# A change to a kernel

A Trainium2 kernel in Tile. Each change is traced through the code before it is run; then its result is given, and at the end why.

## The inputs

From the reference program:

~~~python
D_MODEL = 1024
BATCH = 1
SEQ = 1024
DEPTH = 1
D_CONV = D_MODEL
CONV_WIDTH = 3
N_HEADS = 16
HEAD_DIM = 64
D_ATTN = N_HEADS * HEAD_DIM
ATTN_PATTERNS = ((128, 1), (512, 4), (2048, 16))
QB = 128
IN_COLS = 4 * D_CONV + 4 * D_ATTN + 2 * D_MODEL
EPS = 1e-6
kernel_name = "hybrid_gated_shortconv_dilated_alibi_attn"
_drawn_inputs = setup_inputs
def setup_inputs(seed: int = 0) -> dict:
    key = jax.random.key(seed)
    ks = jax.random.split(key, 10)
    f32 = jnp.float32
    x = jax.random.normal(ks[0], (BATCH, SEQ, D_MODEL), f32)
    norm_g = 1.0 + 0.02 * jax.random.normal(ks[1], (DEPTH, D_MODEL), f32)
    w_in = jax.random.normal(ks[2], (DEPTH, D_MODEL, IN_COLS), f32) * D_MODEL ** -0.5
    b_merge = 0.01 * jax.random.normal(ks[3], (DEPTH, 2 * D_MODEL), f32)
    conv_w = jax.random.normal(ks[4], (DEPTH, CONV_WIDTH, D_CONV), f32) * CONV_WIDTH ** -0.5
    w_out_conv = jax.random.normal(ks[5], (DEPTH, D_CONV, D_MODEL), f32) * D_CONV ** -0.5
    w_out_attn = jax.random.normal(ks[6], (DEPTH, D_ATTN, D_MODEL), f32) * D_ATTN ** -0.5
    w_o = jax.random.normal(ks[7], (DEPTH, D_MODEL, D_MODEL), f32) * D_MODEL ** -0.5
    final_g = 1.0 + 0.02 * jax.random.normal(ks[8], (D_MODEL,), f32)
    return {"x": x, "norm_g": norm_g, "w_in": w_in, "b_merge": b_merge,
            "conv_w": conv_w, "w_out_conv": w_out_conv, "w_out_attn": w_out_attn,
            "w_o": w_o, "final_g": final_g}
def setup_inputs(seed=0):
    import zlib
    import numpy as np
    out = dict(_drawn_inputs(seed))
    spreads = {}
    factors = {'norm_g': 3.994, 'b_merge': 29.547, 'final_g': 8.952}
    for name, (base, spread) in spreads.items():
        noise = np.random.default_rng([zlib.crc32(name.encode()), seed]).standard_normal(out[name].shape)
        drawn = base * np.exp(spread * noise) if base else spread * noise
        out[name] = __import__('jax').numpy.asarray(drawn.astype(out[name].dtype))
    for name, factor in factors.items():
        out[name] = (out[name] * factor).astype(out[name].dtype)
    return out
~~~

## The kernel

This version passes the check below.

~~~python
import math
from contextlib import ExitStack
import numpy as np
import concourse.bass as bass
import concourse.tile as tile
from concourse import mybir
from concourse.masks import make_identity
from concourse._compat import with_exitstack
F32 = mybir.dt.float32
F32R = mybir.dt.float32r
AF = mybir.ActivationFunctionType
OP = mybir.AluOpType
PSUM = bass.MemoryType.PSUM
DRAM = bass.MemoryType.DRAM
P = 128
S = 1024
D = 1024
NK = D // P
NH = 16
ACTP = 5
ACTL = 3
WARM = 6
WARM2 = 8
WARM3 = 12
HD = 64
NP = NH // 2
NB = S // P
EPS = 1e-6
BIG = 1e30
SLOPES = [float(np.exp2(np.float32(-8.0 * (i + 1) / NH))) for i in range(NH)]
def f(ap):
    return ap.bitcast(F32)
@with_exitstack
def layer(ctx, tc, x, norm_g, w_blk, w_v, b_merge, conv_w, w_conv, w_attn, w_o, final_g, tab, sel_in, selb_in, out):
    nc = tc.nc
    ctx.enter_context(nc.allow_low_precision("float32 operands are split exactly into float32r pairs"))
    const = ctx.enter_context(tc.tile_pool(name="const", bufs=1, reuse_waits="tile"))
    wr = ctx.enter_context(tc.tile_pool(name="wr", bufs=4, reuse_waits="tile"))
    small = ctx.enter_context(tc.tile_pool(name="small", bufs=4, reuse_waits="tile"))
    dram = ctx.enter_context(tc.tile_pool(name="dram", bufs=1, space=DRAM))
    ps = ctx.enter_context(tc.tile_pool(name="ps", bufs=1, space=PSUM))
    ident = const.tile([P, P], F32, name="ident")
    make_identity(nc, ident)
    one = const.tile([P, 1], F32, name="one")
    nc.vector.memset(one, 1.0)
    nc.scalar.activation(one, one, AF.Sqrt)
    bm = const.tile([P, 16], F32, name="bm")
    nc.gpsimd.dma_start(bm, b_merge)
    cw = const.tile([P, NK, 3], F32, name="cw")
    nc.gpsimd.dma_start(cw, conv_w)
    v_dram = dram.tile([NP, P, NB * 256], F32, name="v_dram")
    o_dram = dram.tile([NP, P, S], F32, name="o_dram")
    m_dram = dram.tile([NK, P, S], F32, name="m_dram")
    r_dram = dram.tile([NP, 32, P], F32, name="r_dram")
    z_dram = dram.tile([NK, P, S], F32, name="z_dram")
    y_dram = dram.tile([2, NK, P, S], F32, name="y_dram")
    g_dram = dram.tile([2, NK, P, S], F32, name="g_dram")
    qk_dram = dram.tile([NP, 4, P, S], F32, name="qk_dram")
    turn = {}
    def bank(first=0, n=8):
        i = turn[first, n] = (turn.get((first, n), -1) + 1) % n
        return ps.tile([P, 512], F32, tag=f"bank{first + i}", name="bank")
    def split(hi, lo, src, eng=None):
        nc.scalar.copy(hi, src)
        (eng or nc.vector).tensor_sub(lo, src, f(hi))
    def load_w(src, eng=None, after=None):
        raw = wr.tile([P, NK, P], F32, tag="raw", name="raw")
        if after is not None:
            nc.vector.tensor_copy(raw[:, 0, 0:1], after)
        nc.sync.dma_start(raw, src)
        hi = wp.tile([P, NK, P], F32R, name="w_hi")
        lo = wp.tile([P, NK, P], F32R, name="w_lo")
        split(hi, lo, raw, eng)
        return hi, lo
    def mm3(pt, w, m, h):
        whi, wlo = w
        t = slice(h * 512, h * 512 + 512)
        for k, (mhi, mlo) in enumerate(m):
            nc.tensor.matmul(pt, whi[:, k, :], mhi[:, t], start=(k == 0), stop=False)
            nc.tensor.matmul(pt, whi[:, k, :], mlo[:, t], start=False, stop=False)
            nc.tensor.matmul(pt, wlo[:, k, :], mhi[:, t], start=False, stop=(k == NK - 1))
    def rstd_of(ss, y):
        a = small.tile([P, 1], F32, name="rs_a")
        nc.vector.tensor_scalar(a, ss, 1.0 / D, EPS, op0=OP.mult, op1=OP.add)
        r = small.tile([P, 1], F32, name="rs_r")
        nc.scalar.activation(r, a, AF.Sqrt)
        y0 = small.tile([P, 1], F32, name="rs_y")
        nc.vector.reciprocal(y0, r)
        t = small.tile([P, 1], F32, name="rs_t")
        nc.vector.scalar_tensor_tensor(t, y0, y0, a, op0=OP.mult, op1=OP.mult)
        nc.vector.tensor_scalar(y, t, -3.0, y0, op0=OP.add, op1=OP.mult)
    u_cm = tc.tile_pool(name="upool", bufs=1, side="right", reuse_waits="tile")
    upool = u_cm.__enter__()
    H = NK // 2
    def pair_of(pool, name):
        return (pool.tile([P, H, 512], F32R, name=f"{name}_hi", bufs=1), pool.tile([P, H, 512], F32R, name=f"{name}_lo", bufs=1))
    ub = {n: pair_of(upool, n) for n in ("b11", "b21", "b22", "t1", "t2", "t3", "t4")}
    with tc.tile_pool(name="p0", bufs=2, reuse_waits="tile") as p0:
        gb = p0.tile([P, D], F32, name="gb", bufs=1)
        xt = {}
        def load_x(i):
            xt[i] = p0.tile([P, D], F32, name="xt", bufs=3)
            nc.sync.dma_start(xt[i], x[i * P:(i + 1) * P, :])
        def piece(c, d, kh):
            raw = wr.tile([P, 2, 512], F32, tag="raw", name="raw")
            k = 4 * d + 2 * kh
            nc.sync.dma_start(raw, w_v[c, :, k:k + 2, :])
            return raw
        def operand(raw, eng=None):
            hi = p0.tile([P, 2, 512], F32R, name="v_hi", bufs=4)
            lo = p0.tile([P, 2, 512], F32R, name="v_lo", bufs=4)
            split(hi, lo, raw, eng)
            return hi, lo
        nc.scalar.dma_start(gb[0:1], norm_g)
        ones = const.tile([1, P], F32, name="ones")
        nc.vector.memset(ones, -0.5)
        def warm(n):
            pt = bank(5, 1)
            for _ in range(n):
                nc.tensor.transpose(pt[:, :P], ident, ident)
        load_x(0)
        raws = [piece(0, 0, 0), piece(0, 0, 1)]
        load_x(1)
        raws += [piece(0, 1, 0), piece(0, 1, 1)]
        load_x(2)
        warm(WARM)
        for h in range(2):
            pt = bank(6, 2)
            nc.tensor.matmul(pt, ones, gb[0:1, h * 512:h * 512 + 512], start=True, stop=True)
            nc.scalar.copy(gb[:, h * 512:h * 512 + 512], pt)
        warm(WARM2)
        def normed(t):
            if t + 3 < NB:
                load_x(t + 3)
            sq = p0.tile([P, D], mybir.dt.bfloat16, name="sq", bufs=1)
            ss = small.tile([P, 1], F32, name="ss")
            nc.scalar.activation(sq, xt[t], AF.Square, accum_out=ss)
            rs = small.tile([P, 1], F32, name="rs")
            rstd_of(ss, rs)
            xs = xt[t]
            cut = 512 if t == 0 else D
            for g in range(2):
                gs = slice(g * 512, g * 512 + cut)
                if g * 512 % cut == 0:
                    nc.vector.scalar_tensor_tensor(xs[:, gs], xt[t][:, gs], rs, gb[:, gs], op0=OP.mult, op1=OP.mult)
                pt = bank(6, 2).rearrange("p (k q) -> p k q", k=4)
                for k in range(4):
                    nc.tensor.transpose(pt[:, k, :], xs[:, (4 * g + k) * P:(4 * g + k + 1) * P], ident)
                yield pt
        def into(n, j, src, eng=None):
            tt = slice(j * P, (j + 1) * P)
            split(ub[n][0][:, :, tt], ub[n][1][:, :, tt], src, eng)
        def sums(j):
            c12 = p0.tile([P, H, P], F32, name="c12", bufs=1)
            t1, t2, t4 = (p0.tile([P, H, P], F32, name="ts", bufs=2) for _ in range(3))
            for n, pt in enumerate(normed(H + j)):
                if n == 0:
                    nc.vector.tensor_sub(t1, pt, c1[j][:, 0])
                    nc.scalar.copy(c12, pt)
                    into("t1", j, t1)
                else:
                    into("b22", j, pt)
                    nc.vector.tensor_sub(t2, pt, t1)
                    nc.vector.tensor_sub(c12, pt, c12)
            into("t2", j, t2)
            into("t3", j, c12)
            nc.vector.tensor_sub(t4, c1[j][:, 1], t2)
            into("t4", j, t4)
        def prod(pt, n, j, kh, op, first=False):
            tt = slice(j * P, (j + 1) * P)
            bhi, blo = ub[n]
            hi, lo = op
            for i in range(2):
                k = 2 * kh + i
                more = dict(skip_group_check=not first)
                nc.tensor.matmul(pt, bhi[:, k, tt], hi[:, i, :], start=first and k == 0, stop=False, **more)
                nc.tensor.matmul(pt, bhi[:, k, tt], lo[:, i, :], start=False, stop=False, **more)
                nc.tensor.matmul(pt, blo[:, k, tt], hi[:, i, :], start=False, stop=k == H - 1, **more)
        def emit(c, t, v):
            v2 = p0.tile([P, 8, 2, HD], F32R, name="v2", bufs=2)
            split(v2[:, :, 0, :], v2[:, :, 1, :], v.rearrange("p (h d) -> p h d", h=8))
            nc.sync.dma_start(
                v_dram[4 * c:4 * c + 4, :, t * 256:(t + 1) * 256].rearrange("n p e -> p n e"),
                f(v2).rearrange("p (n a) s d -> p n (a s d)", n=4))
        def added(c, t, pt, v):
            vc = p0.tile([P, 512], F32, name="vc")
            nc.vector.tensor_add(vc, pt, v)
            emit(c, t, vc)
        chain = [ps.tile([P, 512], F32, tag=f"bank{j}", name="bank") for j in range(H)]
        x1, a1, c1 = [], [], []
        def first(j):
            c1.append(p0.tile([P, 2, H, P], F32, name="c1", bufs=4))
            for n, pt in enumerate(normed(j)):
                into(("b11", "b21")[n], j, pt)
                nc.scalar.copy(c1[j][:, n], pt)
        def early(j):
            for kh in range(2):
                prod(chain[j], "b11", j, kh, a1[kh], first=True)
            x1.append(p0.tile([P, 512], F32, name="keep1", bufs=2))
            nc.scalar.copy(x1[j], chain[j])
            pt = bank(4, 2)
            for kh in range(2):
                prod(pt, "b21", j, kh, a1[2 + kh], first=True)
            added(0, j, pt, x1[j])
        first(0)
        warm(WARM3)
        a1 += [operand(raws[0]), operand(raws[1])]
        first(1)
        a1 += [operand(raws[2]), operand(raws[3])]
        early(0)
        first(2)
        early(1)
        first(3)
        early(2)
        sums(0)
        early(3)
        sums(1)
        sum_ = []
        for kh in range(2):
            r1, r2 = piece(1, 0, kh), piece(1, 1, kh)
            nc.vector.tensor_add(r1, r1, r2)
            sum_.append(r1)
        s1 = [operand(r) for r in sum_]
        for kh in range(2):
            nc.vector.tensor_sub(sum_[kh], sum_[kh], piece(0, 0, kh))
        s2 = [operand(r) for r in sum_]
        sums(2)
        def product(n, pts, ops, first=False):
            for j in range(H):
                for kh in range(2):
                    prod(pts[j], n, j, kh, ops[kh], first)
        side, x5, u2 = [], [], []
        for j in range(H):
            side.append(ps.tile([P, 512], F32, tag=f"bank{4 + j}", name="bank"))
            for kh in range(2):
                prod(side[j], "t1", j, kh, s1[kh], first=True)
            x5.append(p0.tile([P, 2, 512], F32, tag="c1", name="keep5", bufs=4)[:, 0])
            nc.scalar.copy(x5[j], side[j])
            for kh in range(2):
                prod(chain[j], "t2", j, kh, s2[kh])
            if j % 2 == 0:
                two = p0.tile([P, 2, 512], F32, tag="xt", name="keep2", bufs=3)
            u2.append(two[:, j % 2])
            nc.scalar.copy(u2[j], chain[j])
            if j == 0:
                sums(3)
        for kh in range(2):
            nc.vector.tensor_sub(sum_[kh], piece(0, 1, kh), sum_[kh])
        product("b22", side, [operand(r) for r in sum_])
        for j in range(H):
            added(0, H + j, side[j], u2[j])
        ops = []
        for kh in range(2):
            r1, r2 = piece(0, 0, kh), piece(1, 0, kh)
            nc.vector.tensor_sub(r1, r1, r2)
            ops.append(operand(r1))
        product("t3", chain, ops)
        for j in range(H):
            added(1, H + j, chain[j], x5[j])
        product("t4", chain, [operand(piece(1, 1, kh)) for kh in range(2)])
        for j in range(H):
            emit(1, j, chain[j])
    T1, T2 = slice(0, 512), slice(512, 1024)
    pa_cm = tc.tile_pool(name="pa", bufs=2, side="right", reuse_waits="tile")
    pa = pa_cm.__enter__()
    pc_cm = tc.tile_pool(name="pc", bufs=1, reuse_waits="tile")
    pc = pc_cm.__enter__()
    def sec(c1, c2):
        raw = [wr.tile([P, NK, P], F32, name="raw") for _ in range(2)]
        for r, c in zip(raw, (c1, c2)):
            nc.sync.dma_start(r, w_blk[c])
        a11, a12, a21, a22 = raw[0][:, :H], raw[0][:, H:], raw[1][:, :H], raw[1][:, H:]
        sm = {n: pa.tile([P, H, P], F32, name=n, bufs=1) for n in ("s1", "s2", "s3", "s4")}
        nc.vector.tensor_add(sm["s1"], a21, a22)
        nc.vector.tensor_sub(sm["s2"], sm["s1"], a11)
        nc.vector.tensor_sub(sm["s3"], a11, a21)
        nc.vector.tensor_sub(sm["s4"], a12, sm["s2"])
        def prod(pt, a, b, first=False):
            hi = pa.tile([P, H, P], F32R, name="a_hi", bufs=3)
            lo = pa.tile([P, H, P], F32R, name="a_lo", bufs=3)
            split(hi, lo, a)
            mhi, mlo = ub[b]
            for k in range(H):
                more = dict(skip_group_check=not first)
                nc.tensor.matmul(pt, hi[:, k], mhi[:, k], start=first and k == 0, stop=False, **more)
                nc.tensor.matmul(pt, hi[:, k], mlo[:, k], start=False, stop=False, **more)
                nc.tensor.matmul(pt, lo[:, k], mhi[:, k], start=False, stop=k == H - 1, **more)
        def keep(name, pt):
            v = pa.tile([P, 512], F32, name=name)
            nc.scalar.copy(v, pt)
            return v
        def added(pt, v):
            o = pa.tile([P, 512], F32, name="sec_o", bufs=3)
            nc.vector.tensor_add(o, pt, v)
            return o
        chain = bank()
        prod(chain, a11, "b11", first=True)
        x1 = keep("x1", chain)
        own = bank()
        prod(own, a12, "b21", first=True)
        yield 0, T1, added(own, x1)
        side = bank()
        prod(side, sm["s1"], "t1", first=True)
        x5 = keep("x5", side)
        prod(chain, sm["s2"], "t2")
        u2 = keep("u2", chain)
        prod(side, sm["s4"], "b22")
        yield 0, T2, added(side, u2)
        prod(chain, sm["s3"], "t3")
        yield 1, T2, added(chain, x5)
        prod(chain, a22, "t4")
        yield 1, T1, chain
    def out_tile():
        return pa.tile([P, 512], F32, name="sg")
    for p in range(0, NP, 2):
        for s_ in range(2):
            for i, t, v in sec(32 + 8 * s_ + p, 33 + 8 * s_ + p):
                hi = pc.tile([P, 512], F32R, name="qk_hi", bufs=1)
                lo = pc.tile([P, 512], F32R, name="qk_lo", bufs=1)
                if s_ == 0:
                    nc.scalar.mul(hi, v, -0.125)
                    nc.vector.scalar_tensor_tensor(lo, v, -0.125, f(hi), op0=OP.mult, op1=OP.subtract)
                else:
                    split(hi, lo, v)
                nc.sync.dma_start(qk_dram[p + i, 2 * s_, :, t], f(hi))
                nc.sync.dma_start(qk_dram[p + i, 2 * s_ + 1, :, t], f(lo))
    for c in range(0, NK, 2):
        xc = pc.tile([P, 2, S], F32, name="xc", bufs=1)
        uu = pc.tile([P, 2, 2 + S], F32, name="uu", bufs=1)
        nc.gpsimd.memset(uu[:, :, 0:2], 0.0)
        for i, t, v in sec(c, c + 1):
            nc.scalar.copy(xc[:, i, t], v)
        for i, t, v in sec(16 + c, 17 + c):
            nc.vector.tensor_mul(uu[:, i, 2 + t.start:2 + t.stop], v, xc[:, i, t])
        cv = xc
        for i in range(2):
            w3 = cw[:, c + i]
            nc.scalar.mul(cv[:, i], uu[:, i, 2:2 + S], w3[:, 2:3])
            for j in (1, 0):
                nc.vector.scalar_tensor_tensor(cv[:, i], uu[:, i, j:j + S], w3[:, j:j + 1], cv[:, i], op0=OP.mult, op1=OP.add)
        for i, t, v in sec(8 + c, 9 + c):
            nc.vector.tensor_mul(cv[:, i, t], v, cv[:, i, t])
        for i, t, v in sec(24 + c, 25 + c):
            sg = out_tile()
            nc.scalar.activation(sg, v, AF.Sigmoid)
            nc.vector.tensor_mul(sg, v, sg)
            nc.vector.tensor_mul(sg, sg, cv[:, i, t])
            hi = pc.tile([P, 512], F32R, name="qk_hi", bufs=1)
            lo = pc.tile([P, 512], F32R, name="qk_lo", bufs=1)
            split(hi, lo, sg, nc.gpsimd)
            nc.sync.dma_start(y_dram[0, c + i, :, t], f(hi))
            nc.sync.dma_start(y_dram[1, c + i, :, t], f(lo))
    pc_cm.__exit__(None, None, None)
    at0 = ctx.enter_context(ExitStack())
    ap0 = at0.enter_context(tc.tile_pool(name="at0", bufs=1, reuse_waits="tile"))
    tb = ap0.tile([P, 2, S], F32, name="tb")
    nc.sync.dma_start(tb, tab)
    q2, kh, kl, bias = {}, {}, {}, {}
    def load_qk(hd, pool):
        p, a = divmod(hd, 2)
        n = slice(64 * a, 64 * a + 64)
        for dst, name, src in ((q2, "q2", (0, 1)), (kh, "kh", (2, 2)), (kl, "kl", (3, 3))):
            d = dst[hd] = pool.tile([P, S], F32R, name=name, bufs=1)
            for j in range(2):
                nc.sync.dma_start(f(d[64 * j:64 * j + 64]), qk_dram[p, src[j], n, :])
        bias[hd] = ap0.tile([P, S], F32, name="bias", bufs=2)
        if hd == 0:
            nc.vector.scalar_tensor_tensor(bias[hd], tb[:, 0, :], SLOPES[hd], tb[:, 1, :], op0=OP.mult, op1=OP.add)
        else:
            nc.gpsimd.tensor_scalar(bias[hd], tb[:, 0, :], SLOPES[hd], None, op0=OP.mult)
            nc.gpsimd.tensor_add(bias[hd], bias[hd], tb[:, 1, :])
    load_qk(0, ap0)
    CH = {1: [256], 2: [256], 3: [384], 4: [512], 5: [384, 256], 6: [512, 256], 7: [512, 384], 8: [512, 512]}
    den, pools = {}, []
    def scores(hd, b):
        p, a = divmod(hd, 2)
        if p not in den:
            den[p] = small.tile([P, 2, NB], F32, name="den", bufs=3)
        nk = (b + 1) * P
        prs[hd, b] = pr = (ap0 if b < 4 else pools[b - 4]).tile([P, 512 if b == 2 else nk], F32, name=f"pr{b}", bufs=2 if b >= 4 else 1)
        nm = None
        c0 = 0
        for n in CH[b + 1]:
            sc = bank(0, 2)
            qs = q2[hd][:, b * P:(b + 1) * P]
            nc.tensor.matmul(sc[:, :n], qs, kh[hd][:, c0:c0 + n], start=True, stop=False)
            nc.tensor.matmul(sc[:, :n], qs, kl[hd][:, c0:c0 + n], start=False, stop=True)
            m = min(n, nk - c0)
            off = S - nk + c0
            nm2 = small.tile([P, 1], F32, name="nm", bufs=6)
            nc.vector.tensor_tensor_reduce(
                pr[:, c0:c0 + m], sc[:, :m], bias[hd][:, off:off + m], 1.0,
                3.0e38 if nm is None else nm, OP.add, OP.min, nm2)
            nm = nm2
            c0 += n
            if c0 < nk:
                yield
        nc.scalar.activation(pr[:, :nk], pr[:, :nk], AF.Exp, bias=nm, scale=-1.0, accum_out=den[p][:, a, b:b + 1])
        yield
    HALVES = [(0, 1) if hd < NH - 1 else (1, 0) for hd in range(NH)]
    prs = {}
    START = (1, 6)
    for c in range(0, NK, 2):
        for i, t, v in sec(48 + c, 49 + c):
            sg = out_tile()
            nc.scalar.activation(sg, v, AF.Sigmoid)
            nc.vector.tensor_mul(sg, v, sg)
            nc.sync.dma_start(z_dram[c + i, :, t], sg)
    for s_ in range(2):
        for c in range(0, NK, 2):
            if (s_, c) == START:
                for b in range(4):
                    list(scores(0, b))
            for i, t, v in sec(56 + 8 * s_ + c, 57 + 8 * s_ + c):
                sg = out_tile()
                b = 8 * s_ + c + i
                nc.scalar.activation(sg, v, AF.Sigmoid, bias=bm[:, b:b + 1])
                nc.sync.dma_start(g_dram[s_, c + i, :, t], sg)
    pa_cm.__exit__(None, None, None)
    u_cm.__exit__(None, None, None)
    wp = ctx.enter_context(tc.tile_pool(name="wp", bufs=2, side="right", reuse_waits="tile"))
    y_cm = tc.tile_pool(name="yp", bufs=1, side="right", reuse_waits="tile")
    yp = y_cm.__enter__()
    ghi = yp.tile([P, NK, S], F32R, name="ghi")
    glo = yp.tile([P, NK, S], F32R, name="glo")
    wk_cm = tc.tile_pool(name="wkb", bufs=1, side="right", reuse_waits="tile")
    work = wk_cm.__enter__()
    wc = {}
    def conv_out(c, h, pool, banks=(7, 1)):
        if h == 0:
            gc = wr.tile([P, S], F32, tag="raw", name="raw")
            nc.sync.dma_start(gc, g_dram[0, c])
            wc[c] = load_w(w_conv[c], nc.gpsimd, den[0][:, 1, 0:1] if c == 0 else None), gc
        w, gc = wc[c]
        t = slice(h * 512, h * 512 + 512)
        py = bank(*banks)
        for k in range(NK):
            nc.tensor.matmul(py, w[0][:, k, :], ghi[:, k, t], start=(k == 0), stop=False)
            nc.tensor.matmul(py, w[0][:, k, :], glo[:, k, t], start=False, stop=False)
            nc.tensor.matmul(py, w[1][:, k, :], ghi[:, k, t], start=False, stop=(k == NK - 1))
            yield
        sg = pool.tile([P, 512], F32, tag="otmp", name="sg", bufs=1 if pool is not work else 3)
        nc.vector.tensor_mul(sg, py, gc[:, t])
        nc.sync.dma_start(m_dram[c, :, t], sg)
    ap1 = at0.enter_context(tc.tile_pool(name="at1", bufs=1, reuse_waits="tile"))
    am = {}
    def load_act(c, hi, lo):
        nc.sync.dma_start(f(hi), z_dram[c])
        nc.sync.dma_start(f(lo), o_dram[c])
        for h in range(2):
            t = slice(h * 512, h * 512 + 512)
            act = work.tile([P, 512], F32, tag="otmp", name="act", bufs=3)
            eng = nc.gpsimd if c < ACTP else nc.vector
            eng.tensor_mul(act, f(hi[:, t]), f(lo[:, t]))
            split(hi[:, t], lo[:, t], act, nc.gpsimd if c < ACTL else nc.vector)
        am[c] = hi, lo
    def act_tiles(*where):
        return [pool.tile([P, S], F32R, tag=tag, name=f"a_{tag}", bufs=bufs) for pool, tag, bufs in where]
    with (tc.tile_pool(name="atl", bufs=2, reuse_waits="tile") as atl, tc.tile_pool(name="atm", bufs=2, reuse_waits="tile") as atm,
          tc.tile_pool(name="atn", bufs=2, reuse_waits="tile") as atn, tc.tile_pool(name="at", bufs=2, reuse_waits="tile") as at):
        pools.extend((atm, atm, atn, atl))
        vp = {}
        sel = atl.tile([P, P], F32R, name="sel", bufs=1)
        sel_raw = wr.tile([P, S], F32, tag="raw", name="raw")
        nc.gpsimd.dma_start(sel_raw[:, :P], sel_in)
        nc.scalar.copy(sel, sel_raw[:, :P])
        rrows = [at.tile([P, S], F32R, name=f"rrow{i}", bufs=1) for i in range(1)]
        for rows in rrows:
            nc.gpsimd.memset(f(rows), 0.0)
        def load_v(hd):
            p, a = divmod(hd, 2)
            vp[hd] = at.tile([P, NB, P], F32R, name="vp")
            nc.sync.dma_start(f(vp[hd]), v_dram[p].rearrange("p (b a c) -> p a b c", b=NB, a=2)[:, a])
        ot = {}
        def groups(h):
            q = [4 * h + i for i in range(4)]
            full = [[(kb, q)] for kb in range(q[0] + 1)]
            return full + [[(q[1], q[1:]), (q[3], q[3:])], [(q[2], q[2:])]]
        def transposed(hd, keys):
            pt = bank(2, 3)
            n = 0
            for kb, qs in keys:
                for b in qs:
                    nc.tensor.transpose(pt[:, n:n + P], prs[hd, b][:, kb * P:(kb + 1) * P], ident)
                    n += P
            pp = at.tile([P, 2, 512], F32R, name="pp", bufs=3)
            split(pp[:, 0, :n], pp[:, 1, :n], pt[:, :n])
            return pp
        def values(hd, keys, pp, po):
            c0 = 0
            for kb, qs in keys:
                c1 = c0 + len(qs) * P
                oc = po[:, 512 - len(qs) * P:]
                for s_ in range(2):
                    nc.tensor.matmul(oc, vp[hd][:, kb, :], pp[:, s_, c0:c1], start=kb == 0 and s_ == 0,
                                     stop=s_ == 1, skip_group_check=kb > 0)
                c0 = c1
        def out_of(hd, h, po):
            p, a = divmod(hd, 2)
            t = slice(h * 512, h * 512 + 512)
            n = slice(64 * a, 64 * a + 64)
            tmp = atn.tile([P, 512], F32, name="otmp", bufs=1)
            nc.scalar.copy(tmp[n], po[0:64, :])
            nc.scalar.copy(ot[p][n, t], po[64:128, :])
            nc.gpsimd.tensor_add(ot[p][n, t], ot[p][n, t], tmp[n])
        rrow = {}
        def divide(p):
            r = small.tile([P, 16], F32, name="rden", bufs=2)
            nc.vector.reciprocal(r, den[p].rearrange("p a b -> p (a b)"))
            r2 = small.tile([P, 2, 16], F32R, name="rden2", bufs=2)
            split(r2[:, 0], r2[:, 1], r)
            pt = bank(2, 3)
            nc.tensor.transpose(pt[:32, :P], f(r2).rearrange("p s n -> p (s n)"), ident)
            rt = atn.tile([32, P], F32R, name="rt")
            nc.scalar.copy(rt, pt[:32, :P])
            if p == NP - 1:
                rrow[p] = rt
                return
            nc.sync.dma_start(r_dram[p], f(rt))
            rows = rrows[0]
            nc.sync.dma_start(f(rows[:4]), r_dram[p].rearrange("(r b) q -> r (b q)", r=4))
            rrow[p] = rows
        def gate_last(h):
            t = slice(h * 512, h * 512 + 512)
            nc.vector.tensor_mul(ot[NP - 1][:, t], ot[NP - 1][:, t], f(act7[0][:, t]))
        def last_act(hi, lo):
            p = NP - 1
            for h in range(2):
                t = slice(h * 512, h * 512 + 512)
                pb = bank(2, 3)
                for b in range(4):
                    nc.tensor.matmul(pb[:, b * P:(b + 1) * P], sel_b[:, (4 * h + b) * P:(4 * h + b + 1) * P], rrow[p], start=True, stop=True)
                nc.vector.tensor_mul(ot[p][:, t], pb, ot[p][:, t])
                split(hi[:, t], lo[:, t], ot[p][:, t])
            am[p] = hi, lo
        def spread(p):
            for h in range(2):
                t = slice(h * 512, h * 512 + 512)
                pb = bank(2, 3)
                nc.tensor.matmul(pb, sel, rrow[p][:, t], start=True, stop=True)
                nc.vector.tensor_mul(ot[p][:, t], pb, ot[p][:, t])
            nc.sync.dma_start(o_dram[p], ot[p])
        load_v(0)
        load_qk(1, ap1)
        FILLS = list(range(4, NH))
        FILL = len(FILLS)
        def whole(*a):
            for _ in conv_out(*a):
                pass
        slots = [(hd, h, g, keys) for hd in range(NH) for h in HALVES[hd] for g, keys in enumerate(groups(h))]
        tiles = [(hd, 4 * h + b) for hd in range(NH) for h in HALVES[hd] for b in range(4)][4:]
        chunks = (None for t in tiles for _ in scores(*t))
        AHEAD = (1, 0, 1, 1, 1, 1, 2, 1, 2, 2)
        PER = len(slots) // NH
        for _ in range(7):
            next(chunks)
        pps = {0: transposed(0, slots[0][3])}
        with tc.manual_schedule(engines={mybir.EngineType.PE}):
            for i, (hd, h, g, keys) in enumerate(slots):
                at_ = i % PER
                second = h != HALVES[hd][0]
                if at_ == 0:
                    if hd % 2 == 0:
                        ot[hd // 2] = atl.tile([P, S], F32, name="ot")
                    if hd + 1 < NH:
                        load_v(hd + 1)
                    fill = conv_out(*divmod(FILLS.index(hd), 2), atn) if hd in FILLS else iter(())
                if at_ == 1 and hd + 2 < NH:
                    load_qk(hd + 2, ap1 if hd % 2 else ap0)
                if second and g == 0:
                    if hd == NH - 2:
                        ab = ap0.tile([P, 2, S], F32R, tag="tb", name="a_tb")
                        load_act(0, ab[:, 0], ab[:, 1])
                        load_act(1, *act_tiles((ap0, "q2", 1), (ap0, "kh", 1)))
                        load_act(2, *act_tiles((ap0, "kl", 1), (ap0, "bias", 2)))
                    if hd == NH - 1:
                        load_act(3, *act_tiles((ap1, "q2", 1), (ap1, "kh", 1)))
                        act7 = act_tiles((ap1, "kl", 1), (ap0, "bias", 2))
                        nc.sync.dma_start(f(act7[0]), z_dram[NP - 1])
                        sel_b = atl.tile([32, S], F32R, tag="pr7", name="sel_b", bufs=2)
                        sel_raw = wr.tile([P, S], F32, tag="raw", name="raw")
                        nc.sync.dma_start(sel_raw[:32], selb_in)
                        nc.scalar.copy(sel_b, sel_raw[:32])
                        gate_last(1)
                if i + 1 < len(slots):
                    pps[i + 1] = transposed(slots[i + 1][0], slots[i + 1][3])
                for _ in range(AHEAD[at_]):
                    next(chunks, None)
                next(fill, None)
                if g == 0:
                    po = bank(5, 2)
                values(hd, keys, pps.pop(i), po)
                if i + 1 == len(slots) or slots[i + 1][1] != h or at_ == PER - 1:
                    out_of(hd, h, po)
                    c = 2 * hd + second - 1
                    if 0 <= c < NK:
                        for y, src in ((ghi, y_dram[0, c]), (glo, y_dram[1, c])):
                            nc.vector.tensor_copy(y[:, c, 0:1], den[hd // 2][:, hd % 2, 4 * h:4 * h + 1])
                            nc.sync.dma_start(f(y[:, c]), src)
                if at_ == PER - 1:
                    for _ in fill:
                        pass
                    if hd % 2 == 1:
                        divide(hd // 2)
                    elif hd:
                        spread(hd // 2 - 1)
        gate_last(0)
        last_act(*act7)
        whole(*divmod(FILL, 2), atn)
        for i in range(FILL + 1, 2 * NK):
            whole(*divmod(i, 2), work, (2, 3))
    cb_cm = tc.tile_pool(name="cb", bufs=1, reuse_waits="tile")
    cb = cb_cm.__enter__()
    load_act(4, *act_tiles((ap1, "diag0", 1), (ap1, "diag1", 1)))
    for c in range(5, NK - 1):
        load_act(c, *act_tiles((cb, f"hi{c}", 1), (cb, f"lo{c}", 1)))
    wk_cm.__exit__(None, None, None)
    y_cm.__exit__(None, None, None)
    work = ctx.enter_context(tc.tile_pool(name="work", bufs=2, side="right", reuse_waits="tile"))
    mp = ctx.enter_context(tc.tile_pool(name="mp", bufs=1, side="right", reuse_waits="tile"))
    mq = {n: tuple(mp.tile([P, H, 512], F32R, name=f"m{n}_{e}") for e in ("hi", "lo")) for n in ("b11", "b21", "b22", "t1", "t2")}
    row = mp.tile([P, H, 512], F32, name="m_row")
    mix = mp.tile([P, H, 512], F32, name="m_mix")
    def put(n, k, src):
        split(mq[n][0][:, k], mq[n][1][:, k], src)
    def merged(c, h, w, dst=None):
        t = slice(h * 512, h * 512 + 512)
        m1 = cb.tile([P, 512], F32, name="m1", bufs=2)
        nc.gpsimd.dma_start(m1, m_dram[c, :, t])
        gc = ap0.tile([P, 512], F32, tag=f"pr{2 + h}", name="gc", bufs=1)
        nc.gpsimd.dma_start(gc, g_dram[1, c, :, t])
        py = bank()
        mm3(py, w, [am[k] for k in range(NK)], h)
        sg = work.tile([P, 512], F32, name="sg", bufs=3)
        nc.vector.tensor_mul(sg, py, gc)
        dst = sg if dst is None else dst
        nc.vector.tensor_add(dst, sg, m1)
        return dst
    for c in range(NK):
        w = load_w(w_attn[c])
        k = c % H
        r, x_ = row[:, k], mix[:, k]
        left = merged(c, 0, w)
        put("b21" if c >= H else "b11", k, left)
        if c < H:
            merged(c, 1, w, r)
            nc.vector.tensor_sub(x_, r, left)
            put("t1", k, x_)
        else:
            right = merged(c, 1, w)
            nc.vector.tensor_sub(x_, right, x_)
            put("t2", k, x_)
            put("b22", k, right)
            nc.vector.tensor_sub(r, right, r)
            nc.vector.tensor_sub(x_, left, x_)
    def part(n, d, kh):
        raw = wr.tile([P, 2, 512], F32, tag="raw", name="raw")
        nc.sync.dma_start(raw, w_o[n, :, 4 * d + 2 * kh:4 * d + 2 * kh + 2, :])
        return raw
    def wide(raw, pool, **kw):
        hi = pool.tile([P, 2, 512], F32R, tag="w_hi", name="o_hi", **kw)
        lo = pool.tile([P, 2, 512], F32R, tag="w_lo", name="o_lo", **kw)
        split(hi, lo, raw)
        return hi, lo
    a11 = [wide(part(0, 0, kh), wp) for kh in range(2)]
    cb_cm.__exit__(None, None, None)
    at0.close()
    with tc.tile_pool(name="fo", bufs=1, reuse_waits="tile") as fo:
        xr = []
        for t in range(NB):
            xr.append(fo.tile([P, D], F32, name=f"xr{t}"))
            nc.sync.dma_start(xr[t], x[t * P:(t + 1) * P, :])
        fg = fo.tile([P, D], F32, name="fg")
        nc.gpsimd.dma_start(fg, final_g.to_broadcast([P, D]))
        nc.vector.tensor_scalar(fg, fg, -0.5, None, op0=OP.mult)
        ssq = [fo.tile([P, 2], F32, name=f"ssq{t}") for t in range(NB)]
        ready_ = [0] * NB
        def product(pts, n, ops, first=False):
            mhi, mlo = mq[n]
            more = dict(skip_group_check=not first)
            for j in range(H):
                tt = slice(j * P, (j + 1) * P)
                for k in range(H):
                    hi, lo = (o[:, k % 2, :] for o in ops[k // 2])
                    nc.tensor.matmul(pts[j], mhi[:, k, tt], hi, start=first and k == 0, stop=False, **more)
                    nc.tensor.matmul(pts[j], mhi[:, k, tt], lo, start=False, stop=False, **more)
                    nc.tensor.matmul(pts[j], mlo[:, k, tt], hi, start=False, stop=k == H - 1, **more)
                yield j, pts[j]
        def into_out(t, n, pt, last=False):
            cs = slice(n * 512, n * 512 + 512)
            nc.vector.tensor_add(xr[t][:, cs], pt, xr[t][:, cs])
            if not last:
                return
            sq = fo.tile([P, 512], mybir.dt.bfloat16, name="sq")
            nc.scalar.activation(sq, xr[t][:, cs], AF.Square, accum_out=ssq[t][:, n:n + 1])
            ready_[t] += 1
            if ready_[t] == 1:
                nc.vector.tensor_mul(xr[t][:, cs], xr[t][:, cs], fg[:, cs])
            else:
                fx = fo.tile([P, 512], F32, name="fx", bufs=2)
                nc.vector.tensor_mul(fx, xr[t][:, cs], fg[:, cs])
                ss = small.tile([P, 1], F32, name="ss")
                nc.vector.tensor_add(ss, ssq[t][:, 0:1], ssq[t][:, 1:2])
                rs = small.tile([P, 1], F32, name="rs")
                rstd_of(ss, rs)
                os_ = slice(512 - n * 512, 1024 - n * 512)
                nc.vector.tensor_scalar(fx, fx, rs, None, op0=OP.mult)
                nc.sync.dma_start(out[t * P:(t + 1) * P, cs], fx)
                nc.scalar.mul(xr[t][:, os_], xr[t][:, os_], rs)
                nc.sync.dma_start(out[t * P:(t + 1) * P, os_], xr[t][:, os_])
        chain = [ps.tile([P, 512], F32, tag=f"bank{j}", name="bank") for j in range(H)]
        side = [ps.tile([P, 512], F32, tag=f"bank{H + j}", name="bank") for j in range(H)]
        sm = []
        for kh in range(2):
            r1, r2 = part(1, 0, kh), part(1, 1, kh)
            nc.vector.tensor_add(r1, r1, r2)
            sm.append(r1)
        s1 = [wide(r, fo, bufs=2) for r in sm]
        for j, pt in product(chain, "b11", a11, first=True):
            into_out(j, 0, pt)
        for kh in range(2):
            nc.vector.tensor_sub(sm[kh], sm[kh], part(0, 0, kh))
        s2 = [wide(r, wp) for r in sm]
        for j, pt in product(side, "t1", s1, first=True):
            into_out(H + j, 1, pt)
        for kh in range(2):
            nc.vector.tensor_sub(sm[kh], part(0, 1, kh), sm[kh])
        s4 = [wide(r, fo, bufs=2) for r in sm]
        for j, pt in product(chain, "t2", s2):
            into_out(H + j, 0, pt)
        s3 = []
        for kh in range(2):
            r1, r2 = part(0, 0, kh), part(1, 0, kh)
            nc.vector.tensor_sub(r1, r1, r2)
            s3.append(wide(r1, wp))
        for n, old, src in (("t3", "t1", row), ("t4", "t2", mix)):
            hi, lo = mq[n] = tuple(mp.tile([P, H, 512], F32R, tag=f"m{old}_{e}", name=f"m{n}_{e}") for e in ("hi", "lo"))
            for k in range(0, H, 2):
                split(hi[:, k:k + 2], lo[:, k:k + 2], src[:, k:k + 2])
        for j, pt in product(side, "b22", s4):
            into_out(H + j, 0, pt, True)
        a12 = [wide(part(0, 1, kh), fo, bufs=2) for kh in range(2)]
        for j, pt in product(chain, "t3", s3):
            into_out(H + j, 1, pt, True)
        own = [ps.tile([P, 512], F32, tag=f"bank{H + j}", name="bank") for j in range(H)]
        a22 = [wide(part(1, 1, kh), wp) for kh in range(2)]
        for j, pt in product(own, "b21", a12, first=True):
            into_out(j, 0, pt, True)
        for j, pt in product(chain, "t4", a22):
            into_out(j, 1, pt, True)
def _table():
    d = (np.arange(P)[:, None] + (S - P) - np.arange(S)[None, :]).astype(np.int64)
    mult = ((d <= 128).astype(np.int64) + ((d % 4 == 0) & (d <= 512)) + (d % 16 == 0)) * (d >= 0)
    neg = np.where(mult > 0, -np.log(np.maximum(mult, 1)), BIG)
    return np.stack([np.maximum(d, 0).astype(np.float32), neg.astype(np.float32)], axis=1)
def kernel(x, norm_g, w_in, b_merge, conv_w, w_out_conv, w_out_attn, w_o, final_g):
    import concourse.bacc as _bacc
    from concourse.bass_utils import run_bass_kernel_spmd as _run
    def blocks(w, n):
        k, c = w.shape
        return np.ascontiguousarray(w.reshape(k // P, P, c // n, n).transpose(2, 1, 0, 3))
    w_in = np.asarray(w_in)[0]
    others = np.concatenate([w_in[:, :6 * D], w_in[:, 7 * D:]], axis=1)
    arrays = {
        "x": np.asarray(x).reshape(S, D),
        "norm_g": np.asarray(norm_g).reshape(1, D),
        "w_blk": blocks(others, P),
        "w_v": blocks(w_in[:, 6 * D:7 * D], 512),
        "b_merge": np.asarray(b_merge).reshape(16, P).T,
        "conv_w": np.asarray(conv_w).reshape(3, NK, P).transpose(2, 1, 0),
        "w_conv": blocks(np.asarray(w_out_conv)[0], P),
        "w_attn": blocks(np.asarray(w_out_attn)[0], P),
        "w_o": blocks(np.asarray(w_o)[0], 512),
        "final_g": np.asarray(final_g).reshape(1, D),
        "tab": _table(),
        "sel": np.concatenate([np.tile(np.repeat(np.eye(2, dtype=np.float32), HD, axis=1), (2, 1)), np.zeros((P - 4, P), np.float32)]),
        "selb": np.tile(np.kron(np.eye(2, dtype=np.float32)[:, None, :, None], np.eye(NB, dtype=np.float32)[None, :, None, :])
                        .reshape(2, NB, 2, NB, 1).transpose(0, 1, 3, 2, 4).repeat(HD, axis=4).reshape(2 * NB, S), (2, 1)),
    }
    nc = _bacc.Bacc("TRN2", target_bir_lowering=False, num_devices=1, dynamic_dma_scratch_size=4096)
    ins, args = {}, []
    for name, a in arrays.items():
        a = np.ascontiguousarray(a)
        ins[f"in_{name}"] = a
        args.append(nc.dram_tensor(f"in_{name}", a.shape, F32, kind="ExternalInput").ap())
    out = nc.dram_tensor("out_0", (S, D), F32, kind="ExternalOutput").ap()
    with tile.TileContext(nc, schedule_with_timeline_sim=True) as tc:
        layer(tc, *args, out)
    r = _run(nc, [ins], core_ids=[0])
    return r.results[0]["out_0"].reshape(1, S, D)
~~~

## The check

Each version is built for the chip and then run in the instruction-level simulator with its race detector on. The run must end, and the outputs must be finite and agree with the reference within bounds. A version can fail by a data race, a semaphore race, a deadlock, NaN or inf, wrong values, a read of memory that it has not written, or a refusal by the build. The simulator fills memory that was never written with NaN and refuses most reads of bytes that still belong to an earlier tile. Tile gives a tile its slot at its first write; tiles of one tag take their slots in the order in which the code first writes them, while other ready work may be reordered; a deadlock over slots is found when the kernel is built.

## Change 1, to the kernel above

~~~diff
--- before.py
+++ after.py
@@ -63,11 +63,10 @@
     def split(hi, lo, src, eng=None):
         nc.scalar.copy(hi, src)
         (eng or nc.vector).tensor_sub(lo, src, f(hi))
-    def load_w(src, eng=None, after=None):
-        raw = wr.tile([P, NK, P], F32, tag="raw", name="raw")
-        if after is not None:
-            nc.vector.tensor_copy(raw[:, 0, 0:1], after)
-        nc.sync.dma_start(raw, src)
+    def load_w(src, eng=None, raw=None):
+        if raw is None:
+            raw = wr.tile([P, NK, P], F32, tag="raw", name="raw")
+            nc.sync.dma_start(raw, src)
         hi = wp.tile([P, NK, P], F32R, name="w_hi")
         lo = wp.tile([P, NK, P], F32R, name="w_lo")
         split(hi, lo, raw, eng)
@@ -426,12 +425,22 @@
     wk_cm = tc.tile_pool(name="wkb", bufs=1, side="right", reuse_waits="tile")
     work = wk_cm.__enter__()
     wc = {}
+    def fetch_conv(c, after=None):
+        gc = wr.tile([P, S], F32, tag="raw", name="raw")
+        raw = wr.tile([P, NK, P], F32, tag="raw", name="raw")
+        if after is not None:
+            nc.vector.tensor_copy(gc[:, 0:1], after)
+            nc.vector.tensor_copy(raw[:, 0, 0:1], after)
+        nc.sync.dma_start(raw, w_conv[c])
+        nc.sync.dma_start(gc, g_dram[0, c])
+        wc[c] = raw, gc
     def conv_out(c, h, pool, banks=(7, 1)):
+        if c not in wc:
+            fetch_conv(c)
+        w, gc = wc[c]
         if h == 0:
-            gc = wr.tile([P, S], F32, tag="raw", name="raw")
-            nc.sync.dma_start(gc, g_dram[0, c])
-            wc[c] = load_w(w_conv[c], nc.gpsimd, den[0][:, 1, 0:1] if c == 0 else None), gc
-        w, gc = wc[c]
+            w = load_w(None, nc.gpsimd, w)
+            wc[c] = w, gc
         t = slice(h * 512, h * 512 + 512)
         py = bank(*banks)
         for k in range(NK):
@@ -444,16 +453,21 @@
         nc.sync.dma_start(m_dram[c, :, t], sg)
     ap1 = at0.enter_context(tc.tile_pool(name="at1", bufs=1, reuse_waits="tile"))
     am = {}
-    def load_act(c, hi, lo):
+    def fetch_act(c, hi, lo):
         nc.sync.dma_start(f(hi), z_dram[c])
         nc.sync.dma_start(f(lo), o_dram[c])
+        am[c] = hi, lo
+    def gate_act(c, h):
+        hi, lo = am[c]
+        t = slice(h * 512, h * 512 + 512)
+        act = work.tile([P, 512], F32, tag="otmp", name="act", bufs=3)
+        eng = nc.gpsimd if c < ACTP else nc.vector
+        eng.tensor_mul(act, f(hi[:, t]), f(lo[:, t]))
+        split(hi[:, t], lo[:, t], act, nc.gpsimd if c < ACTL else nc.vector)
+    def load_act(c, hi, lo):
+        fetch_act(c, hi, lo)
         for h in range(2):
-            t = slice(h * 512, h * 512 + 512)
-            act = work.tile([P, 512], F32, tag="otmp", name="act", bufs=3)
-            eng = nc.gpsimd if c < ACTP else nc.vector
-            eng.tensor_mul(act, f(hi[:, t]), f(lo[:, t]))
-            split(hi[:, t], lo[:, t], act, nc.gpsimd if c < ACTL else nc.vector)
-        am[c] = hi, lo
+            gate_act(c, h)
     def act_tiles(*where):
         return [pool.tile([P, S], F32R, tag=tag, name=f"a_{tag}", bufs=bufs) for pool, tag, bufs in where]
     with (tc.tile_pool(name="atl", bufs=2, reuse_waits="tile") as atl, tc.tile_pool(name="atm", bufs=2, reuse_waits="tile") as atm,
@@ -542,16 +556,21 @@
             nc.sync.dma_start(o_dram[p], ot[p])
         load_v(0)
         load_qk(1, ap1)
-        FILLS = list(range(4, NH))
-        FILL = len(FILLS)
-        def whole(*a):
-            for _ in conv_out(*a):
-                pass
+        def pieces():
+            for i in range(2 * NK):
+                pool, banks = (atn, (7, 1)) if i <= 2 * NK - 4 else (work, (2, 3))
+                for _ in conv_out(*divmod(i, 2), pool, banks):
+                    yield
+        fill = pieces()
+        QUOTA = {2: {3: 1, 5: 1, 7: 1}, 3: {2: 1, 5: 1, 8: 1}}
+        every = {i: 1 for i in range(8)}
         slots = [(hd, h, g, keys) for hd in range(NH) for h in HALVES[hd] for g, keys in enumerate(groups(h))]
         tiles = [(hd, 4 * h + b) for hd in range(NH) for h in HALVES[hd] for b in range(4)][4:]
         chunks = (None for t in tiles for _ in scores(*t))
         AHEAD = (1, 0, 1, 1, 1, 1, 2, 1, 2, 2)
         PER = len(slots) // NH
+        todo = {(NH - 2, 5): [(0, 0)], (NH - 2, 6): [(0, 1)], (NH - 2, 7): [(1, 0)], (NH - 2, 8): [(1, 1)], (NH - 2, 9): [(2, 0)],
+                (NH - 1, 0): [(2, 1)], (NH - 1, 9): [(3, 0), (3, 1)]}
         for _ in range(7):
             next(chunks)
         pps = {0: transposed(0, slots[0][3])}
@@ -564,17 +583,16 @@
                         ot[hd // 2] = atl.tile([P, S], F32, name="ot")
                     if hd + 1 < NH:
                         load_v(hd + 1)
-                    fill = conv_out(*divmod(FILLS.index(hd), 2), atn) if hd in FILLS else iter(())
                 if at_ == 1 and hd + 2 < NH:
                     load_qk(hd + 2, ap1 if hd % 2 else ap0)
                 if second and g == 0:
                     if hd == NH - 2:
                         ab = ap0.tile([P, 2, S], F32R, tag="tb", name="a_tb")
-                        load_act(0, ab[:, 0], ab[:, 1])
-                        load_act(1, *act_tiles((ap0, "q2", 1), (ap0, "kh", 1)))
-                        load_act(2, *act_tiles((ap0, "kl", 1), (ap0, "bias", 2)))
+                        fetch_act(0, ab[:, 0], ab[:, 1])
+                        fetch_act(1, *act_tiles((ap0, "q2", 1), (ap0, "kh", 1)))
+                        fetch_act(2, *act_tiles((ap0, "kl", 1), (ap0, "bias", 2)))
                     if hd == NH - 1:
-                        load_act(3, *act_tiles((ap1, "q2", 1), (ap1, "kh", 1)))
+                        fetch_act(3, *act_tiles((ap1, "q2", 1), (ap1, "kh", 1)))
                         act7 = act_tiles((ap1, "kl", 1), (ap0, "bias", 2))
                         nc.sync.dma_start(f(act7[0]), z_dram[NP - 1])
                         sel_b = atl.tile([32, S], F32R, tag="pr7", name="sel_b", bufs=2)
@@ -586,7 +604,14 @@
                     pps[i + 1] = transposed(slots[i + 1][0], slots[i + 1][3])
                 for _ in range(AHEAD[at_]):
                     next(chunks, None)
-                next(fill, None)
+                if hd == 1 and at_ == 3:
+                    fetch_conv(0, den[0][:, 1, 0:1])
+                if hd > 3 and hd % 2 and at_ == 5 and (hd + 1) // 2 - 1 < NK:
+                    fetch_conv((hd + 1) // 2 - 1)
+                for _ in range(QUOTA.get(hd, every if hd > 3 else {}).get(at_, 0)):
+                    next(fill)
+                for c, e in todo.pop((hd, at_), ()):
+                    gate_act(c, e)
                 if g == 0:
                     po = bank(5, 2)
                 values(hd, keys, pps.pop(i), po)
@@ -598,17 +623,14 @@
                             nc.vector.tensor_copy(y[:, c, 0:1], den[hd // 2][:, hd % 2, 4 * h:4 * h + 1])
                             nc.sync.dma_start(f(y[:, c]), src)
                 if at_ == PER - 1:
-                    for _ in fill:
-                        pass
                     if hd % 2 == 1:
                         divide(hd // 2)
                     elif hd:
                         spread(hd // 2 - 1)
         gate_last(0)
         last_act(*act7)
-        whole(*divmod(FILL, 2), atn)
-        for i in range(FILL + 1, 2 * NK):
-            whole(*divmod(i, 2), work, (2, 3))
+        for _ in fill:
+            pass
     cb_cm = tc.tile_pool(name="cb", bufs=1, reuse_waits="tile")
     cb = cb_cm.__enter__()
     load_act(4, *act_tiles((ap1, "diag0", 1), (ap1, "diag1", 1)))
~~~

### Trace

**1. The hunks in order.**
- `load_w` takes `raw` instead of `after`. It writes `w_hi`, `w_lo` in `wp`, two slots each.
- `fetch_conv` writes `gc`, then `raw`, in tag "raw" of `wr` (four slots) and sets `wc[c]`. `conv_out` splits at `h == 0`.
- `load_act` becomes `fetch_act` plus `gate_act`, touching `am`, tag "otmp" and `hi`/`lo`.
- `FILLS`, `FILL` and `whole` go; `pieces()`, `QUOTA`, `every` and `todo` arrive.
- In the slot loop the per-head `fill` goes and `load_act` becomes `fetch_act`.
- Calls to `fetch_conv`, `next(fill)` by quota, and `gate_act` are added. The end-of-head drain goes.
- The tail drains `fill` instead of calling `whole`.

**2. Who fetches each c, and under what names?** `fetch_conv(0, ...)` runs at hd 1, at_ 3. Then `hd > 3 and hd % 2 and at_ == 5` gives hd 5, 7, 9, 11, 13, 15, so c = 2 to 7. For c = 1, `if c not in wc: fetch_conv(c)` fetches on demand. `wc[c]` holds `(raw, gc)`; at h = 0 `load_w(None, nc.gpsimd, w)` turns it into `((hi, lo), gc)`, and h = 1 reads that pair. The `after` operand, `den[0][:, 1, 0:1]`, belongs to head 1, block 0. Its `Exp` comes from the `scores` chunks, which run ahead of the transposes that use them, so it is written by hd 1, at_ 3. The names are sound.

**3. Slots of tag "raw".** Each tile is 4 KiB. `raw` is last read by the split at h = 0, `gc` by the multiply that ends h = 1.
- Half i starts at yield 8i + 1. Six yields pass in hd 2 and 3, then eight per head.
- c = 1 starts at yield 17, which is hd 5, at_ 2. There the resumed generator first finishes half 1, the last reader of `gc0`.
- `fetch_conv(2)` at hd 5, at_ 5 then needs two slots beside `gc1`.
- In a middle trip, hd 9, at_ 5, the live tiles are `gc3`, `gc4`, `raw4`.
- In the last trip, hd 15, half 12 starts at yield 97 (hd 15, at_ 2). `gc6`, `gc7` and `raw7` are live when `sel_raw` is written at at_ 7, which makes four.

Four tiles fit four slots, so no cycle over slots shows here.

**4. PSUM.** Halves 0 to 12 take `(7, 1)`; the po tiles take 5 and 6, transposes 2 to 4, scores 0 and 1. Halves 13 to 15 take `(2, 3)` after yield 104. Since 6 + 12·8 = 102 yields lie inside the loop, these start only in the final drain. No bank is newly shared during the loop.

**5. Do the fill's moving operands exist when it reads them?** The reading lines are `nc.tensor.matmul(py, w[0][:, k, :], ghi[:, k, t], ...)` and its `glo` neighbour, with `yield` after each k. Yield n of a half therefore reads k = n − 1. The writing lines stand lower in the slot body:

`c = 2 * hd + second - 1`, `nc.vector.tensor_copy(y[:, c, 0:1], ...)`, `nc.sync.dma_start(f(y[:, c]), src)`.

They run only where a half ends. `groups(0)` has 1 + 2 = 3 slots and `groups(1)` has 5 + 2 = 7, so `PER` is 10. For hd below 15 the halves end at at_ 2 and at_ 9. The writes are:
- hd 0: none at at_ 2 (c = −1); c = 0 at at_ 9.
- hd 1: c = 1 at at_ 2, c = 2 at at_ 9.
- hd 2: c = 3, then c = 4.
- hd 3: c = 5, then c = 6.
- hd 4: c = 7 at at_ 2.

**6. The first half against that table.**
- hd 2, quota at 3, 5, 7: k = 0, 1, 2, all written by the end of hd 1.
- hd 3, at_ 2: k = 3, written at hd 2, at_ 2.
- hd 3, at_ 5: k = 4, written at hd 2, at_ 9.
- hd 3, at_ 8: k = 5, written at hd 3, at_ 2.
- hd 4, at_ 0, by `every`: k = 6, written at hd 3, at_ 9.
- hd 4, at_ 1: k = 7. Its write comes at hd 4, at_ 2, one slot later.

So the eighth piece reads `ghi[:, 7, 0:512]` and `glo[:, 7, 0:512]` before any instruction in program order has written them.

**7. Could another line or the scheduler repair that order?** `ghi` and `glo` are written nowhere else; `yp` holds them with one buffer each. Dependencies follow the traced access history, so the read at at_ 1 has no writer to wait for, and the later copy and DMA wait for the read instead. PE runs in written order under `manual_schedule(engines={mybir.EngineType.PE})`. The removed code started its fill at hd 4, at_ 0 and took one k per slot, reaching k = 7 at at_ 7, five slots after the write. The new quotas pull the reading ahead by six pieces, and nothing compensates. The bytes lie in the right-hand region that `upool` and `pa` released, or were never written. On every schedule they are not the convolution output.

**8. Split gating.** `fetch_act` at hd 14, at_ 3 sets `am[0..2]`; `todo` gates from at_ 5 to (15, 0). `am[3]` is set at (15, 7) and gated at (15, 9). Every half is gated once, and `hi` and `lo` are loaded whole beforehand. `act` sits in SBUF, so the gpsimd operands are legal. `o_dram[0..3]` come from `spread` at hd 2, 4, 6 and 8, before the loads.

**9. The tail.** Yield 103 resumes half 12, whose `sg` still comes from `atn`, open at that point. Halves 13 to 15 use `work`. The drain ends all 128 yields, so every `m_dram` row gets written. Nothing further fails here.

**10. Weighing.** The slot, bank and naming questions close. The order in step 6 does not: `ghi[:, 7]` is read at hd 4, at_ 1 and written at at_ 2. That is certain on any schedule. It is met as an unwritten or stale read before NaN or wrong sums can reach an output. The forecast is a refused read of memory that does not yet hold this tile's data.

Verdict before the run: it reads memory that it has not written, or goes out of bounds (chance of passing: 4 in 100).

### Result

The version read memory that it had not written, or went out of bounds.

~~~text
RuntimeError: Attempt to read data for sbuf tensor ghi_6680 (id: 1312) accessed memory that's potentially conflicting with
  - t1_lo_99 (line 95, id: 17)
~~~

## Trying a fix

Step 6 found it: the refused tensor `ghi_6680` (id 1312) is the eighth piece's operand. `t1_lo_99` (line 95, id 17) is the `upool` tile whose bytes step 7 expected there. A repair must put k = 7 at hd 4, at_ 3 or later, in the quotas alone.

~~~diff
--- before.py
+++ after.py
@@ -563,5 +563,5 @@
                     yield
         fill = pieces()
-        QUOTA = {2: {3: 1, 5: 1, 7: 1}, 3: {2: 1, 5: 1, 8: 1}}
+        QUOTA = {2: {3: 1, 5: 1, 7: 1}, 3: {2: 1, 5: 1, 8: 1}, 4: {i: 1 for i in range(2, 10)}}
         every = {i: 1 for i in range(8)}
         slots = [(hd, h, g, keys) for hd in range(NH) for h in HALVES[hd] for g, keys in enumerate(groups(h))]
~~~

Head 4 now takes its eight pieces at at_ 2 to 9: k = 6 at at_ 2, k = 7 at at_ 3, after the write that closes at_ 2. Fourteen yields still precede head 5, so the later counts of slots and banks stand. The second half rereads rows already written. What remains is a fault that the refused read hid, perhaps in the split gating or the drain; nothing recounted points to one. Chance of passing: 88 in 100.

The patched version passed the check.

The run confirms that this one quota line suffices; nothing ran on a chip. The patch cures the fault: k = 7 is read after its load. It gives up the fill's pieces at hd 4, at_ 0 and 1 and drops no hunk. "A repair must put k = 7 ... in the quotas alone" is false: `c = 2 * hd + second - 1` could instead load each block earlier, which no run tried.

## Why change 1 failed

By the stated check, most reads of bytes still belonging to an earlier tile are refused. The matmul was traced before any writer of its bytes, so it had no write of them to wait for. Every other read of `ghi`, in this half and in the later ones, follows its load in trace order, so the refused read is that of k = 7.

Before the change the fill took one piece per slot from the start of head 4, and that start kept the last piece behind its load. A chip would multiply by old bytes: the code settles that the needed data is not yet there (not run).

The trace in hindsight. Step 6 decided it, and the recount agrees with its slots.

Step 1 is false where it says `fetch_conv` "writes `gc`, then `raw`". That order holds only for the copies made with `after`. The DMAs write `raw` first, and for c = 1 to 7 they are the only writes.

These numbers recount: 102 yields in the loop, half 12 starting at yield 97, and 128 yields in all.

The first result settles step 7's alternative, "or were never written": the bytes named belonged to an earlier tile. By the stated check a deadlock over slots is found at the build, while this refusal is the simulator's, so that result agrees with step 3's closing. The patched version, with the same totals from head 5 on, then ran through the bank, gating and tail code of steps 4, 8 and 9 and passed, which agrees with their closings.

To carry over. When a change pulls a consumer generator earlier in a software-pipelined loop, tabulate for every piece the slot that reads it against the slot that writes it, including their order inside one slot. The last piece can overtake its load while all earlier ones are safe.
